# A two-layer transformer with expert feed-forward, sparse attention and recurrent mixing

A Trainium2 kernel in raw Bass, and a series of changes to it. Each change is traced through the code, then its result is given.

Activations stay in SBUF as `xT`, with the model dimension on partitions, while the sync engine streams weights as chunks into twelve `ring` buffers, each with its own `landed` semaphore. The PE does the matmuls and transposes into eight PSUM banks, and the scalar and vector engines empty those banks, apply the nonlinear steps and write the next operands. In the expert part the vector engine builds one-hot masks, the PE gathers up to 96 tokens per expert through banks 6 and 7, forms the hidden layer in banks 4 and 5, and adds each result into banks 0 to 3 with `scatter`. Tokens that overflow an expert are handled in further passes under `If`, which use the separate `again` semaphores. All order between engines comes from counted semaphore waits, and dependent vector instructions are mostly serialized by `link`, which increments a semaphore and waits for it.

## The inputs

The reference program's inputs, by name, type and shape:

~~~text
x: float32 [1, 256, 1024]
c: float32 [1, 1024]
w_ada: float32 [1, 1024, 6144]
b_ada: float32 [1, 6144]
g_pre_mix: float32 [1, 1024]
g_post_mix: float32 [1, 1024]
w_in: float32 [1, 1024, 3072]
w_out: float32 [1, 1024, 1024]
lam_q1: float32 [1, 64]
lam_k1: float32 [1, 64]
lam_q2: float32 [1, 64]
lam_k2: float32 [1, 64]
g_subln: float32 [1, 128]
nat_rpb: float32 [1, 8, 15, 31]
g_pre_ffn: float32 [1, 1024]
g_post_ffn: float32 [1, 1024]
w_router: float32 [1, 1024, 32]
b_router: float32 [1, 32]
w1: float32 [1, 32, 1024, 2048]
b1: float32 [1, 32, 2048]
w2: float32 [1, 32, 1024, 1024]
b2: float32 [1, 32, 1024]
norm_mix_g_2: float32 [2, 1024]
norm_ffn_g_2: float32 [2, 1024]
final_norm_g_2: float32 [1024]
even_w_in_2: float32 [1, 1024, 3352]
even_w_out_2: float32 [1, 1024, 1024]
cmp_pos_k_2: float32 [1, 32, 64]
cmp_w1_k_2: float32 [1, 2048, 64]
cmp_w2_k_2: float32 [1, 64, 64]
cmp_pos_v_2: float32 [1, 32, 64]
cmp_w1_v_2: float32 [1, 2048, 64]
cmp_w2_v_2: float32 [1, 64, 64]
odd_w_in_2: float32 [1, 1024, 4096]
odd_w_out_2: float32 [1, 1024, 1024]
hgrn_norm_g_2: float32 [1, 128]
hgrn_lb_logits_2: float32 [1, 1024]
ffn_w1_2: float32 [2, 1024, 2816]
ffn_w3_2: float32 [2, 1024, 2816]
ffn_w2_2: float32 [2, 2816, 1024]
~~~

## The kernel

This version passes the check below. Parts that the changes do not touch are left out, as marked.

~~~python
from contextlib import ExitStack
from types import SimpleNamespace
import numpy as np
import concourse.bass as bass
from concourse import mybir
F32 = mybir.dt.float32
I32 = mybir.dt.int32
U32 = mybir.dt.uint32
ALU = mybir.AluOpType
ACT = mybir.ActivationFunctionType
AX = mybir.AxisListType
P = 128
D = 1024
T = 256
KT = D // P
TT = T // P
EPS = 1e-6
NEG = -1e30
DIFF_HEADS = 4
UNITS = 8
GRID_W = 64
GRID_ROWS = T // GRID_W
NAT_KH, NAT_KW = 8, 16
LAM_INIT = 0.2
ATT_SCALE = 64 ** -0.5
E_N = 32
TOP_K = 4
SLOTS = 96
PASSES = -(-T // SLOTS)
LIMIT = 7.0
ALPHA = 1.702
BIG = 3.0e38
RET_HEADS = 4
NSA_HEADS = 8
CMP_BLOCK, CMP_STRIDE = 32, 16
N_CMP = T // CMP_STRIDE - 1
HG_HEADS = 8
LEVELS = 7
D_FF = 2816
FFN_STEPS = D_FF // 256
RING = 12
CHUNK = 2048
N_ADA_A, N_WIN, N_ADA_B, N_WOUT = 8, 12, 16, 4
PER_EXPERT = 12
C_ADA_A = 0
C_WIN = C_ADA_A + N_ADA_A
C_ADA_B = C_WIN + N_WIN
C_WOUT = C_ADA_B + N_ADA_B
C_MOE = C_WOUT + N_WOUT
C_EIN = C_MOE + PER_EXPERT * E_N
C_EOUT = C_EIN + 14
C_FFN0 = C_EOUT + 4
C_OIN = C_FFN0 + 3 * FFN_STEPS
C_OOUT = C_OIN + 16
C_FFN1 = C_OOUT + 4
EARLY = {}
LATE = {}
def _columns(table, sizes):
    at = 0
    for name, n in sizes:
        table[name] = (at, at + n)
        at += n
    return at
N_EARLY = _columns(EARLY, [("ident", P), ("ones", P), ("before", P), ("flip", P), ("slot", SLOTS), ("eps", 2),
                           ("window", GRID_W), ("alibi", DIFF_HEADS * TT * T)])
N_LATE = _columns(LATE, [("decay", RET_HEADS * 384), ("cos", T), ("sin", T), ("swap", P), ("causal", 384),
                         ("cmp_add", TT * N_CMP), ("cmp_keep", TT * N_CMP), ("levels", (LEVELS + 1) * P)])
def shape_constants():
    p = np.arange(P)
    early = np.zeros((P, N_EARLY), np.float32)
    def put(array, table, name, values):
        a, b = table[name]
        array[:, a:b] = np.asarray(values).reshape(P, b - a)
# ... lines 74 to 77 left out
    put(early, EARLY, "slot", np.tile(np.arange(SLOTS), (P, 1)))
    put(early, EARLY, "eps", np.tile(np.array([EPS, 1e-5]), (P, 1)))
# ... lines 80 to 110 left out
NAMES = """vec_loaded x_loaded early_loaded bias_loaded lam_loaded moe_loaded late_loaded cmp_loaded
# ... lines 112 to 118 left out
f_saved again_step
swapped rot_ready ret_scores ret_weighted ret_out ret_saved ret_sum ret_centred ret_sq ret_ssq ret_root
cmp_x cmp_hidden cmp_act cmp_out cmp_saved gate_ready cmp_scores cmp_shift cmp_exp cmp_probs cmp_turned cmp_turn_saved
nsa_scores nsa_max nsa_probs nsa_weighted nsa_turned nsa_saved nsa_out
hg_level hg_scores hg_placed hg_cross hg_out hg_saved hg_sq hg_ssq hg_root
ffn_silu ffn_hidden ffn_out y_turned y_out_saved out_stored""".split()
PASS_NAMES = """landed chunk_done masks_built gathered xg_saved st_saved glu_ready lin_ready sig_ready
act_ready y_saved pass_over""".split()
class Chain:
    def __init__(self, eng, sem):
        self.eng, self.sem, self.n, self.turn = eng, sem, 0, None
    def value(self):
        return self.n if self.turn is None else self.turn + self.n
    def link(self, ins):
        ins.then_inc(self.sem, 1)
        self.n += 1
        self.eng.wait_ge(self.sem, self.value())
def two_layer_program(nc, x, c, w_ada, b_ada, g_pre_mix, g_post_mix, w_in, w_out, lam_q1, lam_k1, lam_q2,
                      lam_k2, g_subln, nat_rpb, g_pre_ffn, g_post_ffn, w_router, b_router, w1, b1, w2, b2,
                      norm_mix_g_2, norm_ffn_g_2, final_norm_g_2, even_w_in_2, even_w_out_2, cmp_pos_k_2,
                      cmp_w1_k_2, cmp_w2_k_2, cmp_pos_v_2, cmp_w1_v_2, cmp_w2_v_2, odd_w_in_2, odd_w_out_2,
                      hgrn_norm_g_2, hgrn_lb_logits_2, ffn_w1_2, ffn_w3_2, ffn_w2_2, early, late, out):
    with ExitStack() as ctx:
        def sbuf(name, cols, dt=F32, rows=P):
            return ctx.enter_context(nc.sbuf_tensor(name, [rows, cols], dt))
        S = SimpleNamespace(**{n: ctx.enter_context(nc.semaphore(n)) for n in NAMES})
        landed = [ctx.enter_context(nc.semaphore(f"landed{i}")) for i in range(RING)]
        again = SimpleNamespace(**{n: ctx.enter_context(nc.semaphore("again_" + n)) for n in PASS_NAMES[1:]})
        again_landed = [ctx.enter_context(nc.semaphore(f"again_landed{i}")) for i in range(RING)]
        ring = [sbuf(f"ring{i}", CHUNK) for i in range(RING)]
        xT = sbuf("xT", KT * T)
        hT = sbuf("hT", KT * T)
        sq = sbuf("sq", KT * T)
        mixT = sbuf("mixT", KT * T)
# ... lines 153 to 156 left out
        psum = ctx.enter_context(nc.psum_tensor("psum", [P, 8 * 512], F32))
        bank = [psum[:, 512 * i:512 * i + 512] for i in range(8)]
        taken = [0]
        def carve(cols):
            taken[0] += cols
            assert taken[0] <= 1024
            return small[:, taken[0] - cols:taken[0]]
        def const(name):
            return early_sb[:, EARLY[name][0]:EARLY[name][1]]
        ident, ones, before, flip, slot_id, window = (
            const(n) for n in ("ident", "ones", "before", "flip", "slot", "window"))
        eps6, eps5 = const("eps")[:, 0:1], const("eps")[:, 1:2]
        alibi = const("alibi").rearrange("p (h n) -> p h n", h=DIFF_HEADS)
        cols_a, cols_b = carve(P), carve(2)
        silu_c = carve(KT)
        spare = carve(6)
        mod = carve(48)
        pre_scale, post_scale = carve(16), carve(16)
        rstd = sbuf("rstd", T)
        negmax, rsum, lam2 = carve(UNITS * 4), carve(UNITS * 4), carve(4)
        def tiles(a):
            return a.rearrange("p (k t) -> p k t", t=T)
        def region(at, cols):
            assert at + cols <= 15900
            return arena[:, at:at + cols]
# ... lines 182 to 193 left out
        router_w = region(13312, KT * E_N).rearrange("p (k e) -> p k e", k=KT)
        b2_sb = region(13568, D)[0:E_N, :]
        b1_T = region(14592, 16 * E_N).rearrange("p (j e) -> p j e", e=E_N)
        router_b = region(15104, E_N)[0:1, :]
        h_tok = region(0, 2048).rearrange("p (a n) -> p a n", a=TT)
        xg = [region(2048 + 768 * i, KT * SLOTS).rearrange("p (k s) -> p k s", s=SLOTS) for i in range(2)]
        act_sb = region(3584, 768).rearrange("p (k s) -> p k s", s=SLOTS)
        y_sb = [region(4352 + 1024 * i, D)[0:SLOTS, :] for i in range(2)]
        st_sb = [region(6400 + 256 * i, T)[0:SLOTS, :] for i in range(2)]
        pick = [region(6912 + 192 * i, 2 * SLOTS).rearrange("p (a s) -> p a s", a=TT) for i in range(2)]
        pick_g = [region(7296 + 192 * i, 2 * SLOTS).rearrange("p (a s) -> p a s", a=TT) for i in range(2)]
        glu, lin, sig = ([region(7680 + 384 * j + 192 * i, 192).rearrange("p (a s) -> p a s", a=2)
                          for i in range(2)] for j in range(3))
        pos = region(8832, TT * 98).rearrange("p (a e) -> p a e", a=TT)
        gate = region(9028, TT * 34).rearrange("p (a e) -> p a e", a=TT)
        routed = region(9096, TT * E_N).rearrange("p (a e) -> p a e", a=TT)
        logits = region(9160, TT * 36).rearrange("p (a e) -> p a e", a=TT)
        replaced = region(9232, TT * 36).rearrange("p (a e) -> p a e", a=TT)
        top8 = region(9304, TT * 8).rearrange("p (a e) -> p a e", a=TT)
        neg_top, gsum = region(9320, 2), region(9322, 2)
# ... lines 214 to 217 left out
        def late_const(name):
            return late_sb[:, LATE[name][0]:LATE[name][1]]
# ... lines 220 to 258 left out
        def _(sp):
            def slot_free(n):
                if n >= RING:
                    sp.wait_ge(S.chunk_done, n - RING + 1)
            def column_chunks(first, w, n, cols):
                for j in range(n):
                    slot_free(first + j)
                    m = min(256, cols - 256 * j)
                    sp.dma_start(ring[(first + j) % RING][:, 0:KT * m].rearrange("p (k n) -> p k n", k=KT),
                                 w.rearrange("(k p) n -> p k n", p=P)[:, :, 256 * j:256 * j + m]) \
                      .then_inc(landed[(first + j) % RING], 16)
            column_chunks(C_ADA_A, w_ada[0][:, 0:2048], N_ADA_A, 2048)
            column_chunks(C_WIN, w_in[0], N_WIN, 3072)
# ... lines 272 to 287 left out
            with sp.Fori(0, E_N) as e:
                expert_chunks(e, lambda j: sp.wait_ge(S.chunk_done, e * PER_EXPERT + (C_MOE + j - RING + 1)),
                              landed)
            sp.wait_ge(S.count_ready, 1)
            most = sp.value_load(count[0:1, 0:1])
            with sp.If(most > SLOTS):
                sp.wait_ge(S.pass_over, 1)
                expert_chunks(0, lambda j: None, again_landed)
                with sp.Fori(1, E_N) as e:
                    expert_chunks(e, lambda j: sp.wait_ge(again.chunk_done, e * PER_EXPERT + (j - RING + 1)),
                                  again_landed)
                for q in range(1, PASSES - 1):
                    with sp.Fori(0, E_N) as e:
                        expert_chunks(e, lambda j: sp.wait_ge(
                            again.chunk_done, e * PER_EXPERT + (E_N * PER_EXPERT * q + j - RING + 1)), again_landed)
                sp.wait_ge(again.pass_over, 1)
            column_chunks(C_EIN, even_w_in_2[0], 14, 3352)
            column_chunks(C_EOUT, even_w_out_2[0], 4, D)
# ... lines 306 to 366 left out
        N_VEC = 11 + 4 + 1
        @block.tensor
        def _(pe):
            def arrived(n):
                pe.wait_ge(landed[n % RING], 16 * (n // RING + 1))
            def cols(n, m=256):
                return ring[n % RING][:, 0:KT * m].rearrange("p (k n) -> p k n", k=KT)
# ... lines 374 to 386 left out
            def turn_x():
                pe.wait_ge(S.x_loaded, 16)
                for k in range(KT):
                    for a in range(TT):
                        mm = nc.tensor.transpose(bank[k // 2][:, (k % 2) * T + a * P:(k % 2) * T + (a + 1) * P],
                                                 x_tok[:, a, k * P:(k + 1) * P], ident)
                    if k % 2:
                        mm.then_inc(S.x_turned, 1)
            def lam_to_all():
                pe.wait_ge(S.lam_dots, 2)
                nc.tensor.matmul(bank[6][:, 400:402], ones[0:1, :], lam2[0:1, 0:2], start=True, stop=True) \
                  .then_inc(S.lam_spread, 1)
            def ada(j):
                n = C_ADA_A + j if j < N_ADA_A else C_ADA_B + j - N_ADA_A
                arrived(n)
                for h in range(2):
                    for k in range(KT):
                        mm = nc.tensor.matmul(bank[7][:, 2 * j + h:2 * j + h + 1], cols(n)[:, k, h * P:(h + 1) * P],
                                              silu_c[:, k:k + 1], start=(k == 0), stop=(k == KT - 1))
                mm.then_inc(S.chunk_done, 1)
            def sum_squares(i):
                pe.wait_ge(S.sq_ready, i + 1)
                for k in range(KT):
                    mm = nc.tensor.matmul(bank[6][:, 0:T], ones, sq[:, k * T:(k + 1) * T],
                                          start=(k == 0), stop=(k == KT - 1))
                mm.then_inc(S.ssq_ready, 1)
            def project(n, j, src, parts, m=256):
# ... lines 414 to 423 left out
                for kind, i, c0, w_n in todo:
# ... lines 425 to 430 left out
                    at += n_out
                mm.then_inc(S.chunk_done, 1)
            def scores(u):
                if u >= 2:
                    pe.wait_ge(S.neg_max, u - 1)
                q, k = (diff_q, diff_k) if u < DIFF_HEADS else (nat_q, nat_k)
                i = u % DIFF_HEADS
                for m in range(2):
                    for a in range(TT):
                        mm = nc.tensor.matmul(bank[2 * (u % 2) + m][:, a * T:(a + 1) * T],
                                              q[64 * m:64 * m + 64, i, a * P:(a + 1) * P],
                                              k[64 * m:64 * m + 64, i, :], start=True, stop=True)
                mm.then_inc(S.scores_ready, 1)
            def turn_attention(u):
                pe.wait_ge(S.attn_ready, u + 1)
                if u >= 1:
                    pe.wait_ge(S.attn_saved, u)
                for m in range(1 if u < DIFF_HEADS else 2):
                    for b in range(TT):
                        for a in range(TT):
                            mm = nc.tensor.transpose(
                                bank[4 + m][:, b * T + a * P:b * T + (a + 1) * P],
                                score_sb[u % 2][:, m * 512 + a * T + b * P:m * 512 + a * T + (b + 1) * P], ident)
                mm.then_inc(S.attn_turned, 1)
            def heads(u):
                pe.wait_ge(S.attn_saved, u + 1)
                if u >= 1:
                    pe.wait_ge(S.mix_saved, u)
                home = bank[6][:, (u % 2) * T:(u % 2 + 1) * T]
                for m in range(1 if u < DIFF_HEADS else 2):
                    for b in range(TT):
                        if u < DIFF_HEADS:
                            v, dst = diff_v[:, b, u * P:(u + 1) * P], home
                        else:
                            h = 2 * (u - DIFF_HEADS) + m
                            v, dst = nat_v[:, b, h * 64:h * 64 + 64], home[64 * m:64 * m + 64, :]
                        mm = nc.tensor.matmul(dst, v, attn_T[:, m * 512 + b * T:m * 512 + (b + 1) * T],
                                              start=(b == 0), stop=(b == TT - 1))
                mm.then_inc(S.heads_out, 1)
            def ones_over(src, n, into, ready):
                for j in range(n):
                    mm = nc.tensor.matmul(bank[into + j][:, :], ones, src[:, 512 * j:512 * j + 512],
                                          start=True, stop=True)
                mm.then_inc(ready, 1)
            def flip_bias(r):
                if r == 0:
                    pe.wait_ge(S.bias_loaded, 16 * 32)
                    pe.wait_ge(S.x_ready, 1)
                    pe.wait_ge(S.vec_saved, 1)
                else:
                    pe.wait_ge(S.bias_ready, r)
                for i in range(4):
                    mm = nc.tensor.matmul(bank[2 + i], flip, nat_bias[:, 4 * r + i, :], start=True, stop=True)
                mm.then_inc(S.bias_flipped, 1)
            vector_columns()
            turn_x()
            lam_to_all()
            pe.wait_ge(S.c_ready, 1)
            for j in range(N_ADA_A):
                ada(j)
            pe.wait_ge(S.lam_exp, 1)
            sum_squares(0)
            pe.wait_ge(S.h_ready, 1)
            for j in range(N_WIN):
                if j in (4, 8):
                    flip_bias(j // 4 - 1)
                project(C_WIN + j, j, hT, "rows" if j in (4, 5, 10, 11) else "columns")
# ... lines 498 to 539 left out
            for k in range(KT):
                nc.tensor.matmul(bank[k // 2][:, (k % 2) * T:(k % 2 + 1) * T], b2_sb[:, k * P:(k + 1) * P], gates_T,
                                 start=(k % 2 == 0), stop=False, skip_group_check=True)
            def gather(M, r, value):
                pe.wait_ge(M.masks_built, value)
                for k in range(KT):
                    for a in range(TT):
                        nc.tensor.matmul(bank[6 + k // 4][:, (k % 4) * SLOTS:(k % 4 + 1) * SLOTS],
                                         h_tok[:, a, k * P:(k + 1) * P], pick[r][:, a, :],
                                         start=(a == 0), stop=(a == TT - 1))
                for a in range(TT):
                    mm = nc.tensor.transpose(bank[6 + a][0:SLOTS, 384:512], pick_g[r][:, a, :], ident)
                mm.then_inc(M.gathered, 1)
            def scatter(r, last=False):
                for k in range(KT):
                    mm = nc.tensor.matmul(bank[k // 2][:, (k % 2) * T:(k % 2 + 1) * T],
                                          y_sb[r][:, k * P:(k + 1) * P], st_sb[r], start=False, stop=last,
                                          skip_group_check=True)
                return mm
            def expert(M, e, r, land, landed_value):
                pe.wait_ge(M.xg_saved, e + 1)
                for j in range(8):
                    slot = (C_MOE + j) % RING
                    pe.wait_ge(land[slot], landed_value(j))
                    w = ring[slot][:, :].rearrange("p (k f g) -> p k f g", k=KT, g=2)
                    if j % 2 == 0:
                        pe.wait_ge(M.glu_ready, e * 4 + (j // 2 + 1))
                        pe.wait_ge(M.lin_ready, e * 4 + (j // 2 + 1))
                    home = bank[4 + (j // 2) % 2]
                    for g in range(2):
                        for k in range(KT):
                            mm = nc.tensor.matmul(home[:, (j % 2) * 192 + g * SLOTS:(j % 2) * 192 + (g + 1) * SLOTS],
                                                  w[:, k, :, g], xg[r][:, k, :], start=(k == 0), stop=(k == KT - 1))
                    mm.then_inc(M.chunk_done, 1)
                    if j == 3:
                        pe.wait_ge(M.y_saved, e)
                        pe.wait_ge(M.st_saved, e + 1)
                        scatter(1 - r)
                        gather(M, 1 - r, e + 2)
                pe.wait_ge(M.xg_saved, e + 2)
                pe.wait_ge(M.st_saved, e + 2)
                for j in range(8, 12):
                    slot = (C_MOE + j) % RING
                    pe.wait_ge(land[slot], landed_value(j))
                    pe.wait_ge(M.act_ready, e * 4 + (j - 8 + 3))
                    w = ring[slot][:, :].rearrange("p (k n) -> p k n", k=2)
                    for k in range(2):
                        f = 2 * (j - 8) + k
                        for h in range(2):
                            mm = nc.tensor.matmul(bank[6 + h][0:SLOTS, :], act_sb[:, f, :], w[:, k, 512 * h:512 * h + 512],
                                                  start=(f == 0), stop=(f == 7))
                    mm.then_inc(M.chunk_done, 1)
            def all_experts(M, passes, land, turns_before):
                gather(M, 0, 1)
                for q in range(passes):
                    with pe.Fori(0, E_N // 2) as i:
                        for r in range(2):
                            base = q * E_N + r
                            expert(M, i * 2 + base, r, land,
                                   lambda j: i * 32 + 16 * (turns_before(j) + 1 + base))
                pe.wait_ge(M.y_saved, passes * E_N)
                pe.wait_ge(M.st_saved, passes * E_N)
                scatter(1, last=True).then_inc(M.pass_over, 1)
            all_experts(S, 1, landed, lambda j: (C_MOE + j) // RING)
            pe.wait_ge(S.count_ready, 1)
            most = pe.value_load(count[0:1, 0:1])
            with pe.If(most > SLOTS):
# ... lines 607 to 679 left out
            def nsa_turn(u):
                pe.wait_ge(S.nsa_weighted, u + 1)
                if u >= 1:
                    pe.wait_ge(S.nsa_saved, u)
                for h in range(2):
                    for n in range(3):
                        mm = nc.tensor.transpose(bank[4 + h][:, n * P:(n + 1) * P], nsa_s[u % 2][:, h, n * P:(n + 1) * P],
                                                 ident)
                mm.then_inc(S.nsa_turned, 1)
            def nsa_heads(u):
# ... lines 690 to 692 left out
                if br == 0 and i >= 2:
                    pe.wait_ge(S.mix_saved, UNITS + i - 1)
                v = (slc_v, win_v)[br]
                for h in range(2):
# ... lines 697 to 709 left out
            pe.wait_ge(S.mix_ready, 2)
            pe.wait_ge(S.mix_saved, UNITS + 4)
            for j in range(4):
                project(C_EOUT + j, 30 + j, mixT, "columns")
# ... lines 714 to 717 left out
                def down(i):
                    w = ring[n % RING][:, :].rearrange("p (k n) -> p k n", k=2)
                    arrived(n)
                    pe.wait_ge(S.ffn_hidden, layer * FFN_STEPS + i + 1)
                    for k in range(2):
                        for j in range(KT):
                            mm = nc.tensor.matmul(bank[j // 2][:, (j % 2) * T:(j % 2 + 1) * T], w[:, k, j * P:(j + 1) * P],
                                                  ffn_h[i % 2][:, k, :], start=(i == 0 and k == 0 and j % 2 == 0),
                                                  stop=(i == FFN_STEPS - 1 and k == 1), skip_group_check=True)
                    mm.then_inc(S.chunk_done, 1)
# ... lines 728 to 749 left out
            for step in range(2 * (LEVELS + 1)):
                pe.wait_ge(S.hg_level, step + 1)
                if step >= 4:
                    pe.wait_ge(S.hg_placed, step - 3)
                q, k = (hg_q, hg_k) if step < 2 else (hg_qd, hg_kd)
                for n in range(8):
# ... lines 756 to 758 left out
                mm.then_inc(S.hg_scores, 1)
            pe.wait_ge(S.hg_level, 2 * (LEVELS + 1) + 1)
            pe.wait_ge(S.hg_placed, 2 * (LEVELS + 1))
            for h in range(HG_HEADS):
                mm = nc.tensor.matmul(bank[h // 4][:, (h % 4) * P:(h % 4 + 1) * P], hg_kd[:, h, 0:P], hg_qd[:, h, P:T],
                                      start=True, stop=True)
            mm.then_inc(S.hg_scores, 1)
            pe.wait_ge(S.hg_placed, 2 * (LEVELS + 1) + 1)
            for h in range(HG_HEADS):
                home, v = bank[4 + h // 2][:, (h % 2) * T:(h % 2 + 1) * T], hg_v[:, :, h * P:(h + 1) * P]
# ... lines 769 to 786 left out
        def bcast(a, n):
            if len(a.shape) == 2:
                return a.unsqueeze(1).broadcast_to([a.shape[0], n, a.shape[1]])
            return a.broadcast_to([a.shape[0], a.shape[1], n])
        @block.scalar
        def _(act):
            def norm(i, src):
                nc.scalar.activation(sq[:, :], src[:, :], ACT.Square).then_inc(S.sq_ready, 1)
                act.wait_ge(S.ssq_ready, i + 1)
                nc.scalar.activation(rstd[:, :], bank[6][:, 0:T], ACT.Sqrt, bias=eps6, scale=1.0 / D) \
                  .then_inc(S.root_ready, 1)
            def save(j, first, n, *jobs):
                act.wait_ge(S.chunk_done, first + n + 1)
                for dst, a, b, func, scale in jobs:
                    src = bank[j % 2][:, a:b]
                    if len(dst.shape) == 3:
                        src = src.rearrange("p (k n) -> p k n", k=dst.shape[1])
                    ins = nc.scalar.activation(dst, src, func, scale=scale)
                ins.then_inc(S.proj_saved, 1)
# ... lines 806 to 811 left out
            act.wait_ge(S.lam_spread, 1)
            nc.scalar.activation(lam2[:, 2:4], bank[6][:, 400:402], ACT.Exp).then_inc(S.lam_exp, 1)
            act.wait_ge(S.x_ready, 1)
            norm(0, xT)
# ... lines 816 to 821 left out
            for u in range(UNITS + 1):
# ... lines 823 to 828 left out
                if u >= 1:
# ... lines 830 to 836 left out
                    nc.scalar.activation(mixT[:, (u - 1) * T:u * T], bank[6][:, ((u - 1) % 2) * T:((u - 1) % 2 + 1) * T],
                                         ACT.Copy).then_inc(S.mix_saved, 1)
            act.wait_ge(S.mix_saved, UNITS)
            nc.scalar.activation(sq[:, 0:1024], mixT[:, 0:1024], ACT.Square).then_inc(S.sub_sq, 1)
            act.wait_ge(S.sub_ssq, 1)
# ... lines 842 to 855 left out
                ins = nc.scalar.activation(h_tok[:, a, :], psum[:, 1024 * a:1024 * a + 1024], ACT.Copy)
            ins.then_inc(S.tok_saved, 1)
            def save_tokens(M, r, value):
                act.wait_ge(M.gathered, value)
                for k in range(2):
                    ins = nc.scalar.activation(xg[r][:, 4 * k:4 * k + 4, :],
                                               bank[6 + k][:, 0:384].rearrange("p (k s) -> p k s", s=SLOTS), ACT.Copy)
                ins.then_inc(M.xg_saved, 1)
                for a in range(TT):
                    ins = nc.scalar.activation(st_sb[r][:, a * P:(a + 1) * P], bank[6 + a][0:SLOTS, 384:512], ACT.Copy)
                ins.then_inc(M.st_saved, 1)
            def experts(M, passes, before):
                for n in range(2):
                    nc.scalar.activation(spare[:, n:n + 1], eps6, ACT.Copy).then_inc(M.lin_ready, 1)
                save_tokens(M, 0, 1)
                for q in range(passes):
                    with act.Fori(0, E_N // 2) as i:
                        for r in range(2):
                            e, column = i * 2 + (q * E_N + r), i * 2 + r
                            for b in range(4):
                                act.wait_ge(M.glu_ready, e * 4 + (b + 3))
                                act.wait_ge(M.act_ready, e * 4 + (b + 1))
                                for j in range(2):
                                    ins = nc.scalar.activation(
                                        lin[b % 2][:, j, :], bank[4 + b % 2][:, j * 192 + SLOTS:(j + 1) * 192],
                                        ACT.Identity, bias=b1_T[:, 2 * (2 * b + j) + 1, bass.ds(column, 1)])
                                ins.then_inc(M.lin_ready, 1)
                                nc.scalar.activation(sig[b % 2], glu[b % 2], ACT.Sigmoid, scale=ALPHA) \
                                  .then_inc(M.sig_ready, 1)
                                if b == 1:
                                    save_tokens(M, 1 - r, e + 2)
                            act.wait_ge(M.chunk_done, e * PER_EXPERT + (before + 12))
                            nc.scalar.activation(y_sb[r], psum[0:SLOTS, 6 * 512:8 * 512], ACT.Copy).then_inc(M.y_saved, 1)
            experts(S, 1, C_MOE)
            act.wait_ge(S.count_ready, 1)
            most = act.value_load(count[0:1, 0:1])
            with act.If(most > SLOTS):
                act.wait_ge(S.pass_over, 1)
                experts(again, PASSES - 1, 0)
                act.wait_ge(again.pass_over, 1)
            act.wait_ge(S.pass_over, 1)
            nc.scalar.activation(hT[:, :], psum[:, 0:2048], ACT.Copy).then_inc(S.f_saved, 1)
            act.wait_ge(S.f_saved, 1)
            norm(3, hT)
            act.wait_ge(S.x_ready, 3)
            norm(4, xT)
            def twice(dst, lo=0):
                return [(dst[64 * half:64 * half + 64, g, :], g) for half in range(2) for g in range(2)]
# ... lines 904 to 911 left out
            for j, (keys, values) in enumerate(((slc_k, slc_v), (win_k, win_v))):
                home = bank[(27 + j) % 2]
                act.wait_ge(S.chunk_done, C_EIN + 11 + j + 1)
                for dst, g in twice(keys):
                    nc.scalar.activation(dst, home[64 * g:64 * g + 64, 0:T], ACT.Copy)
# ... lines 917 to 930 left out
            act.wait_ge(S.ret_out, 1)
            nc.scalar.activation(mixT[:, 0:1024], psum[:, 0:1024], ACT.Copy).then_inc(S.ret_saved, 1)
            act.wait_ge(S.cmp_shift, 1)
            nc.scalar.activation(cmp_p, cmp_p, ACT.Exp).then_inc(S.cmp_exp, 1)
# ... lines 935 to 942 left out
            for u in range(9):
# ... lines 944 to 951 left out
                if u >= 1:
# ... lines 953 to 955 left out
                    nc.scalar.activation(nsa_T[(u - 1) % 2], psum[:, 4 * 512:6 * 512].rearrange("p (h n) -> p h n", h=2)[:, :, 0:384],
                                         ACT.Copy).then_inc(S.nsa_saved, 1)
                    if u % 2 == 0:
                        i = u // 2 - 1
                        act.wait_ge(S.nsa_out, u)
                        nc.scalar.activation(mixT[:, (4 + i) * T:(5 + i) * T], bank[6 + i % 2][:, 0:T], ACT.Copy) \
                          .then_inc(S.mix_saved, 1)
            act.wait_ge(S.proj_saved, 34)
            norm(5, xT)
            def ffn(first, layer):
                for i in range(FFN_STEPS):
                    w1_at = first + (3 * i - 1 if i else 0)
                    act.wait_ge(S.chunk_done, w1_at + 1)
                    if i >= 2:
                        act.wait_ge(S.ffn_hidden, layer * FFN_STEPS + i - 1)
                    nc.scalar.activation(ffn_s[i % 2], bank[4 + 2 * (i % 2)], ACT.Silu).then_inc(S.ffn_silu, 1)
# ... lines 972 to 988 left out
            act.wait_ge(S.hg_ssq, 1)
            nc.scalar.activation(hT[:, :], psum[:, 0:2048], ACT.Sqrt, bias=eps6, scale=1.0 / P).then_inc(S.hg_root, 1)
            act.wait_ge(S.proj_saved, 54)
            norm(7, xT)
# ... lines 993 to 1001 left out
        def _(dve):
            main_chain = Chain(dve, S.dve_step)
            link = main_chain.link
            V = nc.vector
            def norm(i, src):
                dve.wait_ge(S.root_ready, i + 1)
                link(V.reciprocal(rstd[:, :], rstd[:, :]))
                link(V.tensor_tensor(tiles(sq[:, :]), tiles(src[:, :]), bcast(rstd[:, :], KT), ALU.mult))
            def modulated(scale0, shift0):
                for k in range(KT):
                    ins = V.tensor_scalar(hT[:, k * T:(k + 1) * T], sq[:, k * T:(k + 1) * T],
                                          pre_scale[:, scale0 + k:scale0 + k + 1], mod[:, shift0 + k:shift0 + k + 1],
                                          ALU.mult, ALU.add)
                ins.then_inc(S.h_ready, 1)
            def gained(col):
                for k in range(KT):
                    ins = V.tensor_scalar(hT[:, k * T:(k + 1) * T], sq[:, k * T:(k + 1) * T],
                                          cols_a[:, col + k:col + k + 1], None, ALU.mult)
                ins.then_inc(S.h_ready, 1)
            def onto_x(scale0):
                for k in range(KT):
                    ins = V.scalar_tensor_tensor(out=xT[:, k * T:(k + 1) * T], in0=sq[:, k * T:(k + 1) * T],
                                                 scalar=post_scale[:, scale0 + k:scale0 + k + 1],
                                                 in1=xT[:, k * T:(k + 1) * T], op0=ALU.mult, op1=ALU.add)
                ins.then_inc(S.x_ready, 1)
# ... lines 1027 to 1036 left out
            dve.wait_ge(S.vec_saved, 1)
            dve.wait_ge(S.chunk_done, C_ADA_A + N_ADA_A)
            link(V.tensor_tensor(mod[:, 0:16], bank[7][:, 0:16], cols_a[:, 8:24], ALU.add))
            link(V.scalar_tensor_tensor(out=pre_scale[:, 0:8], in0=mod[:, 8:16], scalar=1.0, in1=cols_a[:, 56:64],
                                        op0=ALU.add, op1=ALU.mult))
            norm(0, xT)
            modulated(0, 0)
            dve.wait_ge(S.lam_exp, 1)
            link(V.scalar_tensor_tensor(out=lam2[:, 0:1], in0=lam2[:, 3:4], scalar=-LAM_INIT, in1=lam2[:, 2:3],
                                        op0=ALU.add, op1=ALU.subtract))
# ... lines 1047 to 1053 left out
            for u in range(UNITS + 1):
# ... lines 1055 to 1068 left out
                if u >= 1:
# ... lines 1070 to 1081 left out
                    ins.then_inc(S.attn_ready, 1)
            dve.wait_ge(S.chunk_done, C_WOUT)
            link(V.tensor_tensor(mod[:, 16:48], bank[7][:, 16:48], cols_a[:, 24:56], ALU.add))
            V.scalar_tensor_tensor(out=pre_scale[:, 8:16], in0=mod[:, 32:40], scalar=1.0, in1=cols_a[:, 72:80],
# ... lines 1086 to 1129 left out
            def pick_tokens(M, r, place, column):
                for a in range(TT):
                    V.tensor_scalar(pick[r][:, a, :], slot_id, pos[:, a, bass.ds(place, 1)], None, ALU.is_equal)
                for a in range(TT):
                    ins = V.tensor_scalar(pick_g[r][:, a, :], slot_id, pos[:, a, bass.ds(place, 1)],
                                          gate[:, a, bass.ds(column, 1)], ALU.is_equal, ALU.mult)
                ins.then_inc(M.masks_built, 1)
            def experts(M, first_pass, passes, before, chain):
                V.memset(y_sb[1], 0.0)
                V.memset(st_sb[1], 0.0)
                for n in range(2, 4):
                    V.memset(spare[:, n:n + 1], 0.0).then_inc(M.glu_ready, 1)
                    V.memset(spare[:, n + 2:n + 3], 0.0).then_inc(M.act_ready, 1)
                pick_tokens(M, 0, first_pass * E_N, 0)
                for q in range(passes):
                    with dve.Fori(0, E_N // 2) as i:
                        start = chain.n
                        chain.turn = i * 16
                        for r in range(2):
                            e, column = i * 2 + (q * E_N + r), i * 2 + r
                            dve.wait_ge(M.gathered, e)
                            pick_tokens(M, 1 - r, i * 2 + ((first_pass + q) * E_N + r + 1), i * 2 + (r + 1))
                            for b in range(4):
                                dve.wait_ge(M.chunk_done, e * PER_EXPERT + (before + 2 * b + 2))
                                for j in range(2):
                                    ins = V.tensor_scalar(glu[b % 2][:, j, :], bank[4 + b % 2][:, j * 192:j * 192 + SLOTS],
                                                          b1_T[:, 2 * (2 * b + j), bass.ds(column, 1)], LIMIT, ALU.add, ALU.min)
                                ins.then_inc(M.glu_ready, 1)
                                l = lin[b % 2]
                                dve.wait_ge(M.lin_ready, e * 4 + (b + 3))
                                chain.link(V.tensor_scalar(l, l, LIMIT, -LIMIT, ALU.min, ALU.max))
                                dve.wait_ge(M.glu_ready, e * 4 + (b + 3))
                                chain.link(V.scalar_tensor_tensor(out=l, in0=l, scalar=1.0, in1=glu[b % 2], op0=ALU.add,
                                                                  op1=ALU.mult))
                                dve.wait_ge(M.sig_ready, e * 4 + (b + 1))
                                V.tensor_tensor(act_sb[:, 2 * b:2 * b + 2, :], l, sig[b % 2], ALU.mult) \
                                 .then_inc(M.act_ready, 1)
                        assert chain.n - start == 16
                    chain.turn = None
                    chain.n += 16 * (E_N // 2 - 1)
# ... lines 1170 to 1172 left out
            with dve.If(most > SLOTS):
                dve.wait_ge(S.pass_over, 1)
                experts(again, 1, PASSES - 1, 0, Chain(dve, S.again_step))
                dve.wait_ge(again.pass_over, 1)
            dve.wait_ge(S.f_saved, 1)
            norm(3, hT)
# ... lines 1179 to 1185 left out
            dve.wait_ge(S.proj_saved, 27)
            dve.wait_ge(S.chunk_done, C_EOUT)
            for i in range(2):
                tok = cmp_in[:, i, :].rearrange("p (n j) -> p n j", j=CMP_STRIDE)
# ... lines 1190 to 1255 left out
            def add_projection(first, j0):
                for j in range(4):
                    dve.wait_ge(S.chunk_done, first + j + 1)
                    part = xT[:, 512 * j:512 * j + 512]
                    V.tensor_tensor(part, part, bank[(j0 + j) % 2], ALU.add).then_inc(S.proj_saved, 1)
            def ffn(first, layer):
                for i in range(FFN_STEPS):
                    w3_at = first + (3 * i if i else 1)
                    dve.wait_ge(S.chunk_done, w3_at + 1)
                    dve.wait_ge(S.ffn_silu, layer * FFN_STEPS + i + 1)
                    V.tensor_tensor(ffn_h[i % 2], ffn_s[i % 2].rearrange("p (k t) -> p k t", k=2),
                                    bank[5 + 2 * (i % 2)].rearrange("p (k t) -> p k t", k=2), ALU.mult) \
                     .then_inc(S.ffn_hidden, 1)
                dve.wait_ge(S.chunk_done, first + 3 * FFN_STEPS)
                V.tensor_tensor(xT[:, :], xT[:, :], psum[:, 0:2048], ALU.add).then_inc(S.x_ready, 1)
            add_projection(C_EOUT, 30)
# ... lines 1272 to 1276 left out
            dve.wait_ge(S.proj_saved, 50)
            for hh in range(2):
                V.memset(hg_near[:, 8 * hh:8 * hh + 8, :], 0.0).then_inc(S.hg_level, 1)
            link(V.memset(hg_pk, 1.0))
            def place(step):
                dve.wait_ge(S.hg_scores, step + 1)
                if step >= 2:
                    dve.wait_ge(S.hg_placed, step - 1)
                lv, hh = step // 2 - 1, step % 2
                mask = late_const("levels")[:, (lv % (LEVELS + 1)) * P:(lv % (LEVELS + 1) + 1) * P]
                at = 1024 * (step % 4)
                V.copy_predicated(hg_near[:, 8 * hh:8 * hh + 8, :], bcast(mask.bitcast(U32), 8),
                                  psum[:, at:at + 1024].rearrange("p (n c) -> p n c", c=P)).then_inc(S.hg_placed, 1)
            for lv in range(LEVELS):
                half = 2 ** lv
                for hh in range(2):
                    def cut(t):
                        flat = t[:, 4 * hh:4 * hh + 4, :].rearrange("p k t -> p (k t)")
                        return flat.rearrange("p (b g s) -> p b g s", g=2, s=half)
                    q, k, f, pk, qd, kd = (cut(t) for t in (hg_q, hg_k, hg_f, hg_pk, hg_qd, hg_kd))
                    n = 512 // half
                    if lv == 0:
                        V.tensor_copy(hg_kd[:, 4 * hh:4 * hh + 4, :], hg_k[:, 4 * hh:4 * hh + 4, :])
                        V.tensor_tensor(hg_qd[:, 4 * hh:4 * hh + 4, :], hg_q[:, 4 * hh:4 * hh + 4, :],
                                        hg_f[:, 4 * hh:4 * hh + 4, :], ALU.mult).then_inc(S.hg_level, 1)
                    else:
                        dve.wait_ge(S.hg_scores, 2 * lv + hh + 1)
                        V.tensor_tensor(kd[:, :, 0, :], k[:, :, 0, :], pk[:, :, 0, :], ALU.mult)
                        V.tensor_tensor(qd[:, :, 1, :], q[:, :, 1, :], f[:, :, 1, :], ALU.mult).then_inc(S.hg_level, 1)
                    dve.wait_ge(S.hg_level, 2 * lv + hh + 3)
                    link(V.tensor_tensor(pk[:, :, 0, :], pk[:, :, 0, :], f[:, :, 1, half - 1:half].broadcast_to([P, n, half]),
                                         ALU.mult))
                    link(V.tensor_tensor(f[:, :, 1, :], f[:, :, 1, :], f[:, :, 0, half - 1:half].broadcast_to([P, n, half]),
                                         ALU.mult))
                    place(2 * lv + hh)
            for hh in range(2):
                place(2 * LEVELS + hh)
            V.tensor_tensor(hg_kd[:, :, 0:P], hg_k[:, :, 0:P], hg_pk[:, :, 0:P], ALU.mult)
            V.tensor_tensor(hg_qd[:, :, P:T], hg_q[:, :, P:T], hg_f[:, :, P:T], ALU.mult).then_inc(S.hg_level, 1)
            dve.wait_ge(S.hg_scores, 2 * (LEVELS + 1) + 1)
            V.tensor_copy(hg_cross, psum[:, 0:1024].rearrange("p (n c) -> p n c", c=P)).then_inc(S.hg_placed, 1)
            dve.wait_ge(S.hg_root, 1)
            link(V.reciprocal(hT[:, :], hT[:, :]))
# ... lines 1320 to 1328 left out
_NAMES = """x c w_ada b_ada g_pre_mix g_post_mix w_in w_out lam_q1 lam_k1 lam_q2 lam_k2 g_subln nat_rpb
# ... lines 1330 to 1332 left out
def kernel(**inputs):
# ... lines 1334 to 1339 left out
    for name, a in given:
        arrays[f"in_{name}_dram"] = a
        args.append(nc.dram_tensor(f"in_{name}_dram", a.shape, mybir.dt.from_np(a.dtype), kind="ExternalInput").ap())
    args.append(nc.dram_tensor("out_0_dram", (1, T, D), F32, kind="ExternalOutput").ap())
# ... lines 1344 to 1347 left out
~~~

## The check

Each version is built for the chip and then run in the instruction-level simulator with its race detector on. The run must end, and the outputs must be finite and agree with the reference within bounds. A version can fail by a data race (a PSUM bank conflict among them), a semaphore race, a deadlock, NaN or inf, wrong values, a read of memory that it has not written, or a refusal by the build. The simulator fills memory that was never written with NaN and refuses most reads of bytes that still belong to an earlier tile.

## Change 1, to the kernel above

~~~diff
--- before.py
+++ after.py
@@ -1280,8 +1280,6 @@
             link(V.memset(hg_pk, 1.0))
             def place(step):
                 dve.wait_ge(S.hg_scores, step + 1)
-                if step >= 2:
-                    dve.wait_ge(S.hg_placed, step - 1)
                 lv, hh = step // 2 - 1, step % 2
                 mask = late_const("levels")[:, (lv % (LEVELS + 1)) * P:(lv % (LEVELS + 1) + 1) * P]
                 at = 1024 * (step % 4)
@@ -1303,9 +1301,7 @@
                         dve.wait_ge(S.hg_scores, 2 * lv + hh + 1)
                         V.tensor_tensor(kd[:, :, 0, :], k[:, :, 0, :], pk[:, :, 0, :], ALU.mult)
                         V.tensor_tensor(qd[:, :, 1, :], q[:, :, 1, :], f[:, :, 1, :], ALU.mult).then_inc(S.hg_level, 1)
-                    dve.wait_ge(S.hg_level, 2 * lv + hh + 3)
-                    link(V.tensor_tensor(pk[:, :, 0, :], pk[:, :, 0, :], f[:, :, 1, half - 1:half].broadcast_to([P, n, half]),
-                                         ALU.mult))
+                    V.tensor_tensor(pk[:, :, 0, :], pk[:, :, 0, :], f[:, :, 1, half - 1:half].broadcast_to([P, n, half]), ALU.mult)
                     link(V.tensor_tensor(f[:, :, 1, :], f[:, :, 1, :], f[:, :, 0, half - 1:half].broadcast_to([P, n, half]),
                                          ALU.mult))
                     place(2 * lv + hh)
~~~

The change removes the `S.hg_placed` wait in `place` and the `S.hg_level` wait before the `pk` update, and issues that update without `link`. Two things are to be checked: whether the in-place updates of `pk` and `f` are ordered against the vector instructions that read or write the same elements, and whether each `copy_predicated` into a half of `hg_near` follows completion of the previous one there.

At lv = 0, hh = 0 the product into `hg_qd` reads 1024 columns of `hg_f`, and its increment takes `S.hg_level` to 3, after the two `hg_near` memsets. The deleted `dve.wait_ge(S.hg_level, 2 * lv + hh + 3)` asked for that 3. The last vector completion now waited for is `link(V.memset(hg_pk, 1.0))`, ahead of the product. The `pk` update has no `link` either, and then the `f` update writes `f[:, :, 1, :]`, the odd columns that the product reads. Neither a wait for the product nor an explicit drain stands between the two, so this write races with that read.

In the level loop, steps 0 to 13, `link` on the `f` update comes after `place(step - 2)` in the queue and before `place(step)`. Steps 14 and 15 have no `link` between them. `place(15)` rewrites the half of `place(13)`, and its `S.hg_scores` wait rests on the PE's `S.hg_placed` wait for 12 and `S.hg_level` wait for 16, both reached before `place(13)`. That second fault lies after all seven levels, so the data race on `hg_f` at level 0 is met first.

Verdict: it fails with a data race.

Result: the version failed with a data race.

~~~text
RaceCondition: Single-core race (core 0)
WRITE(arena) without proper synchronization with prior op READ(arena) which is DVE instruction #1054, but this WRITE is only synchronized with DVE instructions through #1052.
Prior Instruction I-8188 : DVE TensorTensor out=[dt.float32@sq_set:[[2048, 128], [1, 1024]]] in=[dt.float32@arena_set:[[15900, 128], [1, 1024]], dt.float32@arena_set+2048:[[15900, 128], [1, 1024]]] op=AluOpType.mult  update:S[hg_level]++1
Current Instruction I-8190 : DVE TensorTensor out=[dt.float32@arena_set+2049:[[15900, 128], [2, 512]]] in=[dt.float32@arena_set+2049:[[15900, 128], [2, 512]], dt.float32@arena_set+2048:[[15900, 128], [2, 512]]] op=AluOpType.mult  update:S[dve_step]++1
~~~

## Change 2, to the kernel above

This one passes the check and is taken as given; a later change starts from it.

~~~diff
--- before.py
+++ after.py
@@ -169,7 +169,7 @@
         alibi = const("alibi").rearrange("p (h n) -> p h n", h=DIFF_HEADS)
         cols_a, cols_b = carve(P), carve(2)
         silu_c = carve(KT)
-        spare = carve(6)
+        spare = carve(7)
         mod = carve(48)
         pre_scale, post_scale = carve(16), carve(16)
         rstd = sbuf("rstd", T)
@@ -197,14 +197,14 @@
         router_b = region(15104, E_N)[0:1, :]
         h_tok = region(0, 2048).rearrange("p (a n) -> p a n", a=TT)
         xg = [region(2048 + 768 * i, KT * SLOTS).rearrange("p (k s) -> p k s", s=SLOTS) for i in range(2)]
-        act_sb = region(3584, 768).rearrange("p (k s) -> p k s", s=SLOTS)
+        act_sb = region(3584, KT * SLOTS).rearrange("p (k s) -> p k s", s=SLOTS)
         y_sb = [region(4352 + 1024 * i, D)[0:SLOTS, :] for i in range(2)]
         st_sb = [region(6400 + 256 * i, T)[0:SLOTS, :] for i in range(2)]
         pick = [region(6912 + 192 * i, 2 * SLOTS).rearrange("p (a s) -> p a s", a=TT) for i in range(2)]
         pick_g = [region(7296 + 192 * i, 2 * SLOTS).rearrange("p (a s) -> p a s", a=TT) for i in range(2)]
-        glu, lin, sig = ([region(7680 + 384 * j + 192 * i, 192).rearrange("p (a s) -> p a s", a=2)
+        glu, lin, sig = ([region(7680 + 384 * j + 192 * i, 2 * SLOTS).rearrange("p (a s) -> p a s", a=2)
                           for i in range(2)] for j in range(3))
-        pos = region(8832, TT * 98).rearrange("p (a e) -> p a e", a=TT)
+        pos = region(15140, TT * 130).rearrange("p (a e) -> p a e", a=TT)
         gate = region(9028, TT * 34).rearrange("p (a e) -> p a e", a=TT)
         routed = region(9096, TT * E_N).rearrange("p (a e) -> p a e", a=TT)
         logits = region(9160, TT * 36).rearrange("p (a e) -> p a e", a=TT)
@@ -568,11 +568,11 @@
                     home = bank[4 + (j // 2) % 2]
                     for g in range(2):
                         for k in range(KT):
-                            mm = nc.tensor.matmul(home[:, (j % 2) * 192 + g * SLOTS:(j % 2) * 192 + (g + 1) * SLOTS],
+                            mm = nc.tensor.matmul(home[:, (2 * (j % 2) + g) * SLOTS:(2 * (j % 2) + g + 1) * SLOTS],
                                                   w[:, k, :, g], xg[r][:, k, :], start=(k == 0), stop=(k == KT - 1))
                     mm.then_inc(M.chunk_done, 1)
                     if j == 3:
-                        pe.wait_ge(M.y_saved, e)
+                        pe.wait_ge(M.y_saved, e + 1)
                         pe.wait_ge(M.st_saved, e + 1)
                         scatter(1 - r)
                         gather(M, 1 - r, e + 2)
@@ -597,7 +597,7 @@
                             base = q * E_N + r
                             expert(M, i * 2 + base, r, land,
                                    lambda j: i * 32 + 16 * (turns_before(j) + 1 + base))
-                pe.wait_ge(M.y_saved, passes * E_N)
+                pe.wait_ge(M.y_saved, passes * E_N + 1)
                 pe.wait_ge(M.st_saved, passes * E_N)
                 scatter(1, last=True).then_inc(M.pass_over, 1)
             all_experts(S, 1, landed, lambda j: (C_MOE + j) // RING)
@@ -859,7 +859,7 @@
                 act.wait_ge(M.gathered, value)
                 for k in range(2):
                     ins = nc.scalar.activation(xg[r][:, 4 * k:4 * k + 4, :],
-                                               bank[6 + k][:, 0:384].rearrange("p (k s) -> p k s", s=SLOTS), ACT.Copy)
+                                               bank[6 + k][:, 0:4 * SLOTS].rearrange("p (k s) -> p k s", s=SLOTS), ACT.Copy)
                 ins.then_inc(M.xg_saved, 1)
                 for a in range(TT):
                     ins = nc.scalar.activation(st_sb[r][:, a * P:(a + 1) * P], bank[6 + a][0:SLOTS, 384:512], ACT.Copy)
@@ -867,6 +867,7 @@
             def experts(M, passes, before):
                 for n in range(2):
                     nc.scalar.activation(spare[:, n:n + 1], eps6, ACT.Copy).then_inc(M.lin_ready, 1)
+                nc.scalar.activation(spare[:, 2:3], eps6, ACT.Copy).then_inc(M.y_saved, 1)
                 save_tokens(M, 0, 1)
                 for q in range(passes):
                     with act.Fori(0, E_N // 2) as i:
@@ -877,7 +878,7 @@
                                 act.wait_ge(M.act_ready, e * 4 + (b + 1))
                                 for j in range(2):
                                     ins = nc.scalar.activation(
-                                        lin[b % 2][:, j, :], bank[4 + b % 2][:, j * 192 + SLOTS:(j + 1) * 192],
+                                        lin[b % 2][:, j, :], bank[4 + b % 2][:, (2 * j + 1) * SLOTS:(2 * j + 2) * SLOTS],
                                         ACT.Identity, bias=b1_T[:, 2 * (2 * b + j) + 1, bass.ds(column, 1)])
                                 ins.then_inc(M.lin_ready, 1)
                                 nc.scalar.activation(sig[b % 2], glu[b % 2], ACT.Sigmoid, scale=ALPHA) \
@@ -1137,7 +1138,7 @@
             def experts(M, first_pass, passes, before, chain):
                 V.memset(y_sb[1], 0.0)
                 V.memset(st_sb[1], 0.0)
-                for n in range(2, 4):
+                for n in range(3, 5):
                     V.memset(spare[:, n:n + 1], 0.0).then_inc(M.glu_ready, 1)
                     V.memset(spare[:, n + 2:n + 3], 0.0).then_inc(M.act_ready, 1)
                 pick_tokens(M, 0, first_pass * E_N, 0)
@@ -1147,12 +1148,11 @@
                         chain.turn = i * 16
                         for r in range(2):
                             e, column = i * 2 + (q * E_N + r), i * 2 + r
-                            dve.wait_ge(M.gathered, e)
                             pick_tokens(M, 1 - r, i * 2 + ((first_pass + q) * E_N + r + 1), i * 2 + (r + 1))
                             for b in range(4):
                                 dve.wait_ge(M.chunk_done, e * PER_EXPERT + (before + 2 * b + 2))
                                 for j in range(2):
-                                    ins = V.tensor_scalar(glu[b % 2][:, j, :], bank[4 + b % 2][:, j * 192:j * 192 + SLOTS],
+                                    ins = V.tensor_scalar(glu[b % 2][:, j, :], bank[4 + b % 2][:, 2 * j * SLOTS:(2 * j + 1) * SLOTS],
                                                           b1_T[:, 2 * (2 * b + j), bass.ds(column, 1)], LIMIT, ALU.add, ALU.min)
                                 ins.then_inc(M.glu_ready, 1)
                                 l = lin[b % 2]
~~~

## Change 3, on top of change 2

~~~diff
--- before.py
+++ after.py
@@ -25,7 +25,7 @@
 ATT_SCALE = 64 ** -0.5
 E_N = 32
 TOP_K = 4
-SLOTS = 96
+SLOTS = 64
 PASSES = -(-T // SLOTS)
 LIMIT = 7.0
 ALPHA = 1.702
@@ -1138,7 +1138,7 @@
             def experts(M, first_pass, passes, before, chain):
                 V.memset(y_sb[1], 0.0)
                 V.memset(st_sb[1], 0.0)
-                for n in range(3, 5):
+                for n in range(2, 4):
                     V.memset(spare[:, n:n + 1], 0.0).then_inc(M.glu_ready, 1)
                     V.memset(spare[:, n + 2:n + 3], 0.0).then_inc(M.act_ready, 1)
                 pick_tokens(M, 0, first_pass * E_N, 0)
~~~

The change lowers `SLOTS` from 96 to 64, which raises `PASSES` to 4, and moves the vector engine's opening memsets of `spare` down one column. Two things are to be checked: whether the columns of `spare` that the vector engine clears are distinct from, or ordered against, the scalar engine's write of `spare[:, 2:3]`, and whether `pos` and the `again` counts cover the additional pass.

The scalar engine's `experts` opens with copies into `spare` columns 0 and 1 and then `spare[:, 2:3]`, all above `act.wait_ge(M.gathered, value)` in `save_tokens`. The vector engine's `for n in range(2, 4):` now memsets columns 2 and 3, and through `n + 2` columns 4 and 5, all above its first wait in `experts`, on `M.chunk_done`. Column 2 is in both lists. To order the two writes, one engine would have to pass a wait for an increment that the other gives at or after its write, directly or through the waits and increments of a third engine. The waits on `M.lin_ready`, `M.glu_ready` and `M.act_ready` all stand below both writes, so column 2 has two unordered writers.

`PASSES` is 256 / 64 = 4, so `first_pass + q` reaches 3 and the highest `place` is 3 * 32 + 30 + 2 = 128, inside the 130 columns of `pos`. The `again` passes number 3: `again.y_saved` receives 1 + 96, and `passes * E_N + 1` asks for 97. This place holds.

No printed line reads column 2 of `spare`, so a chip's results would not depend on which lands last; the check's rule still makes it a data race.

Verdict: it fails with a data race.

Result: the version failed with a data race.

~~~text
RaceCondition: Single-core race (core 0)
WRITE(small) without proper synchronization with prior op WRITE(small) which is Activation instruction #89, but this WRITE is only synchronized with Activation instructions through #84.
Prior Instruction I-6332 : ACT Activation out=[dt.float32@small_set+140:[[1024, 128], [1, 1]]] in=[dt.float32@early_sb_set+576:[[2690, 128], [1, 1]], 0, 1, 0] func=ActivationFunctionType.Copy  update:S[y_saved]++1
Current Instruction I-7652 : DVE Memset out=[dt.float32@small_set+140:[[1024, 128], [1, 1]]] mode=Const constant=0  update:S[glu_ready]++1
~~~

## Change 4, to the kernel above

~~~diff
--- before.py
+++ after.py
@@ -1147,12 +1147,11 @@
                         chain.turn = i * 16
                         for r in range(2):
                             e, column = i * 2 + (q * E_N + r), i * 2 + r
-                            dve.wait_ge(M.gathered, e)
                             pick_tokens(M, 1 - r, i * 2 + ((first_pass + q) * E_N + r + 1), i * 2 + (r + 1))
                             for b in range(4):
                                 dve.wait_ge(M.chunk_done, e * PER_EXPERT + (before + 2 * b + 2))
                                 for j in range(2):
-                                    ins = V.tensor_scalar(glu[b % 2][:, j, :], bank[4 + b % 2][:, j * 192:j * 192 + SLOTS],
+                                    ins = V.tensor_scalar(glu[b % 2][:, j, :], bank[4 + b % 2][:, 2 * j * SLOTS:(2 * j + 1) * SLOTS],
                                                           b1_T[:, 2 * (2 * b + j), bass.ds(column, 1)], LIMIT, ALU.add, ALU.min)
                                 ins.then_inc(M.glu_ready, 1)
                                 l = lin[b % 2]
~~~

The change removes the vector engine's wait on `M.gathered` before `pick_tokens` in the expert loop and writes the `glu` source columns through `SLOTS`. Two things are to be checked: whether the remaining waits on `M.chunk_done` order the rewriting of `pick[1 - r]` and `pick_g[1 - r]` after the `gather` that read them, and whether the new slice of `bank[4 + b % 2]` names the columns that `expert` writes.

`pick[1 - r]` and `pick_g[1 - r]` at expert e still hold the masks of expert e - 1. The PE read them in gather number e, which is `gather(M, 0, 1)` when e = 1 and otherwise follows chunk 3 of expert e - 2. The vector engine reaches `pick_tokens` for expert e only after its four `M.chunk_done` waits of expert e - 1, the last for 12(e - 1) + before + 8. Chunk 7 of expert e - 1 gives that count. It stands behind gather number e in the PE's program, and PE matmuls and transposes complete in program order, so the masks have been read. At e = 0 there is no gather from `pick[1]` yet in the first pass, and the second pass begins behind `dve.wait_ge(S.pass_over, 1)`.

`expert` writes `home` from `(j % 2) * 192 + g * SLOTS`. For g = 0 that is columns 0 to 95 and 192 to 287. With `SLOTS` = 96, `2 * j * SLOTS:(2 * j + 1) * SLOTS` gives 0:96 at j = 0 and 192:288 at j = 1, the same columns. The scalar engine still waits on `M.glu_ready` before it reads that bank, so the two engines stay apart there.

Verdict: it passes the check.

Result: the version passed the check.
